# A change to a kernel

A Trainium2 kernel in raw Bass. Each change is traced through the code before it is run; then its result is given, and at the end why.

## The inputs

From the reference program:

~~~python
D_MODEL = 1024
BATCH = 1
SEQ = 1024
DEPTH = 1
CHUNK = 64
MIX_WIDTH = D_MODEL
CONV_WIDTH = MIX_WIDTH // 2
CONV_KERNEL = 31
HGRN_WIDTH = MIX_WIDTH - CONV_WIDTH
HGRN_HEAD_DIM = 128
HGRN_HEADS = HGRN_WIDTH // HGRN_HEAD_DIM
IN_WIDTH = 2 * CONV_WIDTH + 4 * HGRN_WIDTH
D_FF = -(-8 * D_MODEL // (3 * 256)) * 256
N_MOD = 6
EPS = 1e-6
kernel_name = "hymba_conformer_hgrn2_adaln_block"
_drawn_inputs = setup_inputs
def setup_inputs(seed: int = 0) -> dict:
    key = jax.random.key(seed)
    ks = jax.random.split(key, 20)
    nrm = lambda k, shape, s: jax.random.normal(k, shape, jnp.float32) * s
    gain = lambda k, shape: 1.0 + nrm(k, shape, 0.05)
    return {
        "x": nrm(ks[0], (BATCH, SEQ, D_MODEL), 1.0),
        "c": nrm(ks[1], (BATCH, D_MODEL), 1.0),
        "w_ada": nrm(ks[2], (DEPTH, D_MODEL, N_MOD * D_MODEL), D_MODEL ** -0.5),
        "b_ada": nrm(ks[3], (DEPTH, N_MOD * D_MODEL), 0.02),
        "g_pre_mix": gain(ks[4], (DEPTH, D_MODEL)),
        "g_post_mix": gain(ks[5], (DEPTH, D_MODEL)),
        "w_in": nrm(ks[6], (DEPTH, D_MODEL, IN_WIDTH), D_MODEL ** -0.5),
        "conv_w": nrm(ks[7], (DEPTH, CONV_KERNEL, CONV_WIDTH), CONV_KERNEL ** -0.5),
        "conv_b": nrm(ks[8], (DEPTH, CONV_WIDTH), 0.02),
        "conv_ln_g": gain(ks[9], (DEPTH, CONV_WIDTH)),
        "conv_ln_b": nrm(ks[10], (DEPTH, CONV_WIDTH), 0.02),
        "hgrn_lower_bounds": nrm(ks[11], (DEPTH, HGRN_WIDTH), 0.1),
        "hgrn_norm_g": gain(ks[12], (DEPTH, HGRN_HEAD_DIM)),
        "w_out": nrm(ks[13], (DEPTH, MIX_WIDTH, D_MODEL), MIX_WIDTH ** -0.5),
        "g_pre_ffn": gain(ks[14], (DEPTH, D_MODEL)),
        "g_post_ffn": gain(ks[15], (DEPTH, D_MODEL)),
        "w_ffn_in": nrm(ks[16], (DEPTH, D_MODEL, 2 * D_FF), D_MODEL ** -0.5),
        "w_ffn_out": nrm(ks[17], (DEPTH, D_FF, D_MODEL), D_FF ** -0.5),
    }
def setup_inputs(seed=0):
    import zlib
    import numpy as np
    out = dict(_drawn_inputs(seed))
    spreads = {}
    factors = {'conv_b': 6.503, 'conv_ln_g': 2.985, 'conv_ln_b': 8.0, 'hgrn_norm_g': 3.073}
    for name, (base, spread) in spreads.items():
        noise = np.random.default_rng([zlib.crc32(name.encode()), seed]).standard_normal(out[name].shape)
        drawn = base * np.exp(spread * noise) if base else spread * noise
        out[name] = __import__('jax').numpy.asarray(drawn.astype(out[name].dtype))
    for name, factor in factors.items():
        out[name] = (out[name] * factor).astype(out[name].dtype)
    return out
~~~

## The kernel

This version passes the check below. Parts that the changes do not touch are left out, as marked.

~~~python
from contextlib import ExitStack
import concourse.bass as bass
from concourse import mybir
F32 = mybir.dt.float32
F32R = mybir.dt.float32r
BF16 = mybir.dt.bfloat16
I32 = mybir.dt.int32
ALU = mybir.AluOpType
ACT = mybir.ActivationFunctionType
AX_X = mybir.AxisListType.X
ds = bass.ds
P = 128
D = 1024
S = 1024
KT = D // P
TT = S // P
HALF = 512
HALF_COLUMNS = (slice(0, HALF), slice(HALF, 2 * HALF))
QUARTERS = [slice(n * HALF // 2, (n + 1) * HALF // 2) for n in range(4)]
CHUNK = 64
TAPS = 31
HEADS = 4
# ... lines 23 to 26 left out
EPS = 1e-6
HALVES = [1, 2, 4, 8, 16, 32, 64]
RAW = 2
WS = 3
N_IN = 6 * 4
N_OUT = KT
ROW_C, ROW_BADA, ROW_GPRE1, ROWS_FIRST, ROW_GPOST1, ROW_GPRE2, ROW_GPOST2 = 0, 8, 56, 64, 64, 72, 80
ROW_CB, ROW_LNG, ROW_LNB, ROW_LB, ROW_NG, ROWS = 88, 92, 96, 100, 104, 105
CONV_KINDS = (("gate", 4), ("val", 0), ("i", 16), ("f", 12), ("q", 8))
CHUNKS = [(kind, t, base + t) for t in range(4) for kind, base in CONV_KINDS] + [("og", t, 20 + t) for t in range(4)]
SLOTS = ["VT", "VT", "DIAG", "DIAG", "S", "M"] + ["S"] * 6 + ["KDT", "KDT", "C", "C", "O", "O", "OT", "OT"]
ACT_SLOTS = ("VT", "KDT", "O", "OT")
PLACES = [1, 1, 4, 4, 7, 10, 10, 13, 16, 19, 22, 25, 28, 28, 30, 30, 33, 34, 39, 39]
PLACES_LAST = [0, 0, 3, 3, 5, 7, 7, 9, 11, 13, 15, 17, 19, 19, 21, 21, 24, 25, 30, 31]
# ... lines 41 to 48 stand in the diff
TAP_STEPS = 2 * (TAPS - len(LATE_TAPS))
TAPS_FIRST = [42, 35, 35, 42]
# ... lines 51 to 62 left out
OPERAND = [A11, A12, S3, S4, S1, A22, S2]
PRODUCT_OF = [OPERAND.index(n) for n in range(7)]
TILES = 4
# ... lines 66 to 68 left out
def weight_places():
    at = {"a0": 0, "b0": 1, "b1": 2, "a1": 3, "s1": 4, "s2": 5, "s4": 6}
    spare = 7
    made = {}
    for e in range(E0, FFT + 1):
        at["s3"] = at["b0"]
        made[e] = at
# ... lines 76 to 88 left out
class Tally:
    def __init__(self, eng, sem):
        self.eng, self.sem, self.n = eng, sem, 0
    def done(self, instruction):
        instruction.then_inc(self.sem, 1)
        self.n += 1
    def wait(self, behind=0):
        self.eng.wait_ge(self.sem, self.n - behind)
# ... lines 97 to 105 left out
    return sum(SLOTS[m] in kinds for m in range(n))
A_HEAD = slot_count(ACT_SLOTS, len(SLOTS))
# ... lines 108 to 113 stand in the diff
    w_out_d = t_in["w_out"].rearrange("l (kt p) n -> (l p) kt n", p=P)
    w_up_d = t_in["w_ffn_in"].rearrange("l (kt p) n -> (l p) kt n", p=P)
    w_down_d = t_in["w_ffn_out"].rearrange("l (f p) n -> (l p) f n", p=P)
    gg_d = nc.dram_tensor("gg_rows", (2, D), F32).ap()
    ctx = ExitStack()
    with ctx:
        def sem(name):
            return ctx.enter_context(nc.semaphore(name))
        def group(specs):
            made = []
            with ExitStack() as place:
                for name, shape, dt in specs:
                    made.append(place.enter_context(nc.sbuf_tensor(name, shape, dt)))
            return made
        def keep(name, shape, dt=F32):
            return ctx.enter_context(nc.sbuf_tensor(name, shape, dt))
        ident = keep("ident", [P, P])
        ones = keep("ones", [P, P])
# ... lines 132 to 136 left out
        vec = keep("vec", [P, ROWS])
        conv_w_col = keep("conv_w_col", [P, TAPS * CT])
        mod = keep("mod", [P, 48])
        cond = keep("cond", [P, KT])
        gs = keep("gs", [P, 2, KT])
        gg = keep("gg", [P, 2, KT])
        lb_tmp = keep("lb_tmp", [P, 4, HEADS])
        one_less_lb = keep("one_less_lb", [P, HEADS])
        ss = keep("ss", [P, 4, TT])
# ... lines 146 to 152 stand in the diff
        raw = keep("raw", [P, RAW, D])
        w_hi = keep("w_hi", [P, WS, D], F32R)
        w_lo = keep("w_lo", [P, WS, D], F32R)
        ha_hi = keep("ha_hi", [P, 4, S], F32R)
# ... lines 157 to 164 stand in the diff
            ("on", [P, TT, P], F32), ("ot", [P, HEADS, S], F32), ("y4", [P, CT, S], F32), ("og", [P, S], F32),
            ("ada", [P, 2, D], F32), ("acc", [P, D], F32), ("sg", [P, S], F32), ("u", [P, S + TAPS - 1], F32),
            ("masks_late", [P, len(HALVES), P // 2], F32), ("keys", [P, 2, HALF], F32), ("late_taps", [P, S], F32), ("late_next", [P, 2, S], F32)])
        ln_sum_, ln_sum_sq, ln_sq = sg, u[:, 0:S], ada
        wo_hi, wo_lo, x1, xs, tail_tmp = group([
            ("wo_hi", [P, N_OUT - WS, D], F32R), ("wo_lo", [P, N_OUT - WS, D], F32R), ("x1", [P, TT, D], F32),
            ("xs", [P, 4, D], F32), ("tail_tmp", [P, 2, D], F32)])
        _, early_full = group([("before_early_full", [P, 2 * (N_OUT - WS) + TT + 6, D], F32),
# ... lines 173 to 177 left out
        _, t_lo_f, _, gate = group([("before_t_lo_f", [P, TT + 2 + 6, D], F32), ("t_lo_f", [P, 3, 4, HALF], F32),
# ... lines 179 to 181 left out
        pair = [ctx.enter_context(nc.psum_tensor(f"pair{i}", [P, S], F32)) for i in range(4)]
        def bank(i):
            return pair[i // 2][:, (i % 2) * HALF:(i % 2 + 1) * HALF]
# ... lines 185 to 189 left out
        vec_turned = sem("vec_turned")
        vec_ready = sem("vec_ready")
# ... lines 192 to 204 stand in the diff
        full_act = sem("full_act")
        hi_ready = sem("hi_ready")
        h_ready = sem("h_ready")
        raw_loaded = [sem(f"raw_loaded{i}") for i in range(RAW)]
        w_split = sem("w_split")
# ... lines 210 to 355 left out
        def turn_group(g):
            return g % KT, g // KT
# ... lines 358 to 369 stand in the diff
                eng.wait_ge(s_, n)
            eng.sem_inc(passed, 1)
        block = ctx.enter_context(nc.Block())
        @block.sync
        def _(sp):
            def load(g, src, ready):
                if ready is not None:
                    apart(sp, (w_split, ready))
                sp.dma_start(raw[:, g % RAW, :] if src.shape[1] != KT else
                             raw[:, g % RAW, :].rearrange("p (kt c) -> p kt c", kt=KT), src
                             ).then_inc(raw_loaded[g % RAW], 16)
            def load_chunk(g):
                ready = g - 1 if g >= RAW else None
                if g < N_IN:
                    base = CHUNKS[g][2]
                    load(g, w_in_d[:, :, base * P:(base + 1) * P], ready)
                else:
                    n = g - N_IN
                    load(g, w_out_d[:, OUT_K[n]:OUT_K[n] + 1, :], ready)
            def load_ada(n):
# ... lines 390 to 396 left out
                t, j = divmod(n, KT)
# ... lines 398 to 420 stand in the diff
                if 0 < g < N_IN + WS - 4:
                    load_chunk(g + 4)
                for n in ada_rows(g):
                    load_ada(n + 2)
            def load_gain(call, dst):
                sp.dma_start(dst, gg_d[call:call + 1, :].to_broadcast([P, D])).then_inc(gg_loaded, 16)
# ... lines 427 to 441 left out
            def load_half(e, k):
                base = e * P + (D_FF if k[0] == "b" else 0)
                rows = slice(0, 4) if k[1] == "0" else slice(4, 8)
# ... lines 445 to 512 left out
        def _(pool):
# ... lines 514 to 554 left out
            def split_at(g):
                split(g, 16 * (g // RAW + 1), None if g < WS else g - WS + 1)
# ... lines 557 to 563 left out
            def add_late_tap(t, n):
                pool.wait_ge(late_product, len(LATE_TAPS) * t + n + 1)
                for h, cols in enumerate(HALF_COLUMNS):
                    if n > 1:
                        pool.wait_ge(late_added, LATE_SUMS * t + 2 * (n - 1) + h - 1)
                    pool.tensor_tensor(late_taps[:, cols], late_taps[:, cols], late_next[:, (n - 1) % 2, cols], ALU.add
                                       ).then_inc(late_added, 1)
            def mix_head(t):
                pool.wait_ge(act_slots, A_HEAD * (t + 1))
                pool.wait_ge(*chunk_freed(20 + t))
# ... lines 574 to 585 stand in the diff
                if g > 20:
# ... lines 587 to 726 left out
        def _(act):
            me = Tally(act, act_self)
            def root_mean_square(src, junk, col, which, count):
                me.done(act.activation(junk, src, ACT.Square, accum_out=ss[:, which, col:col + 1]))
                me.wait()
                return act.activation(rs[:, which, col:col + 1], ss[:, which, col:col + 1], ACT.Sqrt,
                                      scale=1.0 / count, bias=EPS)
            a = lambda t, n: t.rearrange("l (r c) -> (l r) c", c=P)
            act.dma_start(rows_a[ROW_C:ROW_C + KT, :], a(t_in["c"], KT)).then_inc(c_loaded, 16)
            act.dma_start(rows_a[ROW_BADA:ROW_BADA + 48, :], a(t_in["b_ada"], 48)).then_inc(first_loaded, 16)
            act.dma_start(rows_a[ROW_GPRE1:ROW_GPRE1 + KT, :], a(t_in["g_pre_mix"], KT)).then_inc(first_loaded, 16)
            for row, name, n in ((ROW_GPOST1, "g_post_mix", 8), (ROW_GPRE2, "g_pre_ffn", 8), (ROW_GPOST2, "g_post_ffn", 8),
# ... lines 739 to 741 left out
                act.dma_start(rows_a[row:row + n, :], a(t_in[name], n)).then_inc(vec_loaded, 16)
            act.dma_start(rows_b[:, :], t_in["conv_w"].rearrange("l j (t c) -> (l j t) c", c=P)).then_inc(vec_loaded, 16)
            act.wait_ge(c_turned, 1)
            act.activation(cond[:, :], bank(7)[:, 0:KT], ACT.Silu).then_inc(cond_ready, 1)
            def hi_parts(call, full, groups):
# ... lines 747 to 781 stand in the diff
                act.wait_ge(w_used, g - WS + 1)
                act.activation(w_hi[:, g % WS, :], raw[:, g % RAW, :], ACT.Copy).then_inc(hi_done, 1)
            def evacuate(g):
                kind, t, _ = CHUNKS[g]
# ... lines 786 to 797 left out
                elif kind == "f":
# ... lines 799 to 804 left out
                    act.activation(f[:, :], f[:, :], ACT.Identity, scale=one_less_lb[:, t:t + 1],
                                   bias=lb_tmp[:, 2, t:t + 1]).then_inc(fk_ready, 1)
# ... lines 807 to 879 left out
            def late_products(t, some):
                for n in some:
# ... lines 882 to 889 left out
                    act.activation(dst, u[:, j:j + S], ACT.Copy, scale=tap_weight(j, t)).then_inc(late_product, 1)
            def ln_step(piece):
                if 20 <= piece < 24:
# ... lines 893 to 898 left out
                    act.activation(ln_sq[:, t % 2, :], y4[:, t, :], ACT.Square).then_inc(ln_act, 1)
                if piece == 28:
                    act.wait_ge(ln_pe, 2)
                    act.activation(pair[2][:, :], pair[2][:, :], ACT.Ln, scale=1.0 / (CT * P), bias=EPS).then_inc(ln_act, 1)
# ... lines 903 to 909 stand in the diff
                for piece in range(0 if period else 16, 40 if period < 4 else 32):
# ... lines 911 to 931 left out
            def swish(t):
                act.wait_ge(ln_dve, CT + t + 1)
                act.activation(y4[:, t, :], y4[:, t, :], ACT.Silu, scale=vec[:, ROW_LNG + t:ROW_LNG + t + 1],
                               bias=vec[:, ROW_LNB + t:ROW_LNB + t + 1]).then_inc(ln_act, 1)
# ... lines 936 to 1031 left out
            def operands_behind(e, s):
# ... lines 1033 to 1039 left out
                first = 0 if e >= E0 else 2
                if s == first:
                    operand_high(bk, S1, u2a, (op_sum, 4 * bk + 2))
# ... lines 1043 to 1049 stand in the diff
            operand_high(0, A11, u1, u1_ready(0))
            operand_high(0, S3, s3_raw, (op_sum, 1))
# ... lines 1052 to 1086 left out
        def _(dve):
# ... lines 1088 to 1092 left out
            def other_vectors():
                dve.wait_ge(vec_turned, 2)
                me.done(dve.tensor_copy(vec[:, ROWS_FIRST:ROWS], bank(7)[:, ROWS_FIRST:ROWS]))
                me.done(dve.tensor_copy(conv_w_col[:, :], bank(7)[:, P:P + TAPS * CT]))
                me.wait()
                lbv = vec[:, ROW_LB:ROW_LB + HEADS]
                dve.tensor_tensor(lb_tmp[:, 0, :], lbv, lbv, ALU.subtract).then_inc(vec_ready, 1)
            def lower_bounds():
                dve.wait_ge(cond_ready, 2)
                me.done(dve.reciprocal(lb_tmp[:, 2, :], lb_tmp[:, 1, :]))
                me.wait()
                me.done(dve.tensor_tensor(lb_tmp[:, 3, :], lb_tmp[:, 1, :], lb_tmp[:, 2, :], ALU.mult))
                me.wait()
                me.done(dve.tensor_tensor(lb_tmp[:, 2, :], lb_tmp[:, 3, :], lb_tmp[:, 3, :], ALU.subtract))
                me.wait()
                dve.tensor_scalar(one_less_lb[:, :], lb_tmp[:, 2, :], -1.0, 1.0, ALU.mult, ALU.add).then_inc(vec_ready, 1)
            def normalise(dst, src, col, which):
# ... lines 1110 to 1195 stand in the diff
                                      ALU.subtract).then_inc(h_ready, 1)
# ... lines 1197 to 1212 stand in the diff
            dve.wait_ge(p_clear, 1)
            def gated(t):
# ... lines 1215 to 1220 left out
                dve.tensor_tensor(backwards(u[:, :], TAPS - 1 + HALF), sg[:, HALF:S].rearrange("p (i n) -> p i n", n=P),
                                  val[:, HALF:S].rearrange("p (i n) -> p i n", n=P), ALU.mult).then_inc(u_evac, 1)
# ... lines 1223 to 1376 left out
            def mix_low(n, src):
                kt = OUT_K[n]
                hi, lo = (ha_hi, ha_lo) if kt < 4 else (hb_hi, hb_lo)
# ... lines 1380 to 1391 left out
            def scaled_product(i, src, dst, count, gain=ggb):
                dve.wait_ge(tail_ss, count)
                me.done(dve.reciprocal(rs[:, 1, i:i + 1], rs[:, 1, i:i + 1]))
                me.wait()
                dve.scalar_tensor_tensor(out=dst, in0=src, scalar=rs[:, 1, i:i + 1], in1=gain[:, :],
                                         op0=ALU.mult, op1=ALU.mult).then_inc(tail_read, 1)
            def residual(i):
# ... lines 1399 to 1402 left out
                dve.wait_ge(x1_loaded[i // 2], 16)
                dve.tensor_tensor(x1[:, i, :], x1[:, i, :], tail_tmp[:, 1, :], ALU.add).then_inc(tail_done, 1)
# ... lines 1405 to 1411 stand in the diff
                if i in (4, 5):
                    modulate(1, modulated_to, range(4 * (i - 4), 4 * (i - 3)))
# ... lines 1414 to 1417 left out
            def conv_product(e):
                dve.wait_ge(gate_silu, e + 1)
                dve.wait_ge(w_used, chunk_at("U", e) + 1)
                for dst, cols in ((u2[e], slice(HALF, S)), (u1, slice(0, HALF))):
                    dve.tensor_tensor(dst[:, :], gate[:, cols], gu_pair(e, 1)[:, cols], ALU.mult).then_inc(conv_u, 1)
# ... lines 1423 to 1493 left out
            def operands_behind(e, s):
# ... lines 1495 to 1511 left out
                if s == 1:
# ... lines 1513 to 1524 stand in the diff
            dve.wait_ge(t_full, 4)
# ... lines 1526 to 1590 left out
        def _(pe):
# ... lines 1592 to 1595 left out
            pe.wait_ge(cond_ready, 1)
# ... lines 1597 to 1602 left out
            def turn_tiles(call, src, groups):
                for g in groups:
                    kt, half = turn_group(g)
                    if g >= 4:
# ... lines 1607 to 1675 stand in the diff
                for s_, (w, x) in enumerate(steps):
                    for half in range(2):
                        cols = slice(half * HALF, (half + 1) * HALF)
                        i_ = pe.matmul(dst[:, cols], w, x[:, cols], start=first and s_ == 0, stop=last and s_ == 2)
                return i_
            def project(dst, slot):
                for kt in range(KT):
                    hi, lo = (ha_hi, ha_lo) if kt < 4 else (hb_hi, hb_lo)
# ... lines 1684 to 1686 left out
            def pe_slot(t, n):
# ... lines 1688 to 1692 left out
                kind = SLOTS[n]
# ... lines 1694 to 1774 left out
            def out_tile(i, steps):
                tokens = slice(i * P, (i + 1) * P)
                for n in steps:
# ... lines 1778 to 1781 left out
                    hi, lo = (ha_hi, ha_lo) if kt < 4 else (hb_hi, hb_lo)
# ... lines 1783 to 1807 left out
                i_ = out_tile(i, range(WS))
# ... lines 1809 to 1815 stand in the diff
                w = slice(kt * P, (kt + 1) * P)
                wh, wl = w_hi[:, slot, w], w_lo[:, slot, w]
                for s_, (a, x) in enumerate([(wh, hi), (wh, lo), (wl, hi)]):
                    i_ = pe.matmul(dst[:, cols], a, x[:, kt % 4, cols], start=kt == 0 and s_ == 0,
                                   stop=kt == KT - 1 and s_ == 2)
                return i_
            def gate_up(e):
                for n in range(2):
                    g = chunk_at("GU"[n], e)
                    pe.wait_ge(w_split, g + 1)
# ... lines 1826 to 1871 left out
            def end_tile(m):
# ... lines 1873 to 1883 left out
                for n, at in enumerate((S3, A22) if i >= TILES else (A11, A12)):
                    hi, lo = op_hi[:, at, tokens], op_lo[:, at, tokens]
# ... lines 1886 to 1893 left out
            pe.wait_ge(w_split, F0 + 1)
# ... lines 1895 to 1897 left out
            pe.wait_ge(w_split, F0 + 2)
            pe.wait_ge(tail_read, TT)
            for kt in range(KT):
                if kt == 3:
                    turn_tiles(1, xs, range(8, 11))
                project_part(pair[1], (F0 + 1) % WS, kt, 0)
# ... lines 1904 to 1910 stand in the diff
                        i_.then_inc(w_used, 1)
# ... lines 1912 to 1926 left out
def kernel(**inputs):
# ... lines 1928 to 1931 left out
    def late_turns_backwards(a):
        a = np.array(a).reshape(2, 4, P, D)
        a[1] = a[1, :, ::-1].copy()
        return a.reshape(1, S, D)
    arrays, t_in = {}, {}
    for name, shape in _SHAPES:
        a = np.ascontiguousarray(inputs[name])
# ... lines 1939 to 1944 stand in the diff
    build(nc, t_in, out)
    result = run_bass_kernel_spmd(nc, [arrays], core_ids=[0])
    return late_turns_backwards(result.results[0]["out"])
~~~

## The check

Each version is built for the chip and then run in the instruction-level simulator with its race detector on. The run must end, and the outputs must be finite and agree with the reference within bounds. A version can fail by a data race, a semaphore race, a deadlock, NaN or inf, wrong values, a read of memory that it has not written, or a refusal by the build. The simulator fills memory that was never written with NaN and refuses most reads of bytes that still belong to an earlier tile. The race detector takes semaphore waits and drains, with what follows from them, as order. Queue order serves between TensorE's matmuls and transposes, except in the row-tile case below; on another engine it does not order a compute instruction's write after an earlier compute instruction's read, whatever the distance. It also counts as data races, when nothing orders them, two engines on one PSUM bank and 32-partition quadrant, reads included; two matmuls from different row tiles of one tiling mode into one bank and quadrant; and two Pool instructions in which different Q7 cores both read or both write the same 16 partitions, the cores being counted from each operand's start partition. A wait on an engine's compute instruction covers its earlier compute instructions. Most reads of SBUF or PSUM bytes last written under another tensor's name are refused, padding included.

## Change 1, to the kernel above

~~~diff
--- before.py
+++ after.py
@@ -41,8 +41,10 @@
 KEYS_FOR = {2: 4, 4: 6, 6: 7, 7: 8, 8: 9, 9: 10, 10: 11}
 U_AT = 16
 OUT_HIGH = 5
-ADA_RING = 3
-GROUPS = [(0, 0), (1, 0), (0, 1), (1, 1)] + [(kt, half) for kt in range(2, KT) for half in range(2)]
+BLOCKS = [[0], [1], [2, 3], [4, 5], [6, 7]]
+BLOCK_OF = [b for b, kts in enumerate(BLOCKS) for _ in kts]
+ROWS_ACT = 5
+H0 = KT + 1
 M_SLOT = 5
 LATE_TAPS = range(27, 31)
 LATE_SUMS = 2 * (len(LATE_TAPS) - 1)
@@ -108,6 +110,7 @@
 D_HEAD = len(SLOTS) - A_HEAD
 def build(nc, t_in, out):
     x_d = t_in["x"].rearrange("a (i p) d -> (a p) i d", p=P)
+    xt_d = t_in["xt"].rearrange("a (kt p) s -> (a p) kt s", p=P)
     out_d = out.rearrange("a (i p) d -> (a p) i d", p=P)
     w_ada_d = t_in["w_ada"].rearrange("l (kt p) n -> (l p) kt n", p=P)
     w_in_d = t_in["w_in"].rearrange("l (kt p) n -> (l p) kt n", p=P)
@@ -146,7 +149,6 @@
         rs = keep("rs", [P, 4, TT])
         ggb_r, = group([("ggb_r", [P, D], F32R)])
         ggb = keep("ggb", [P, D])
-        full0 = ggb[:, :].rearrange("p (s n) -> p s n", s=2)
         scale_bias = keep("scale_bias", [P, KT])
         raw_r, w_hi_f, w_lo_f = group([("raw_r", [P, RAW, D], F32R), ("w_hi_f", [P, WS, D], F32),
                                        ("w_lo_f", [P, WS, D], F32)])
@@ -157,8 +159,10 @@
         ha_lo = keep("ha_lo", [P, 4, S], F32R)
         hb_hi = keep("hb_hi", [P, 4, S], F32R)
         hb_lo = keep("hb_lo", [P, 4, S], F32R)
-        x0, ada0, acc0 = group([("x0", [P, TT, D], F32), ("ada0", [P, ADA_RING, KT, 2, 2 * P], F32),
-                                      ("acc0", [P, 2, 2, 4 * P], F32)])
+        x0, ada0, _, acc0, root0 = group([("x0", [P, KT, S], F32), ("ada0", [P, 2 * KT * D], F32),
+                                          ("before_acc0", [P, D + HALF], F32), ("acc0", [P, 2, 2, 4 * P], F32),
+                                          ("root0", [P, S], F32)])
+        squared = (w_hi_f[:, 2, :], w_lo_f[:, 2, :])
         qk, f, tt, vt, v, pmat, kdt, state, on, ot, y4, og, ada, acc, sg, u, masks_late, keys, late_taps, late_next = group([
             ("qk", [P, 2, S], F32), ("f", [P, S], F32), ("tt", [P, S], F32), ("vt", [P, S], F32),
             ("v", [P, TT, P], F32), ("pmat", [P, TT, P], F32), ("kdt", [P, TT, P], F32), ("state", [P, TT, P], F32),
@@ -192,13 +196,20 @@
         cond_ready = sem("cond_ready")
         x_loaded = [sem(f"x_loaded{i}") for i in range(TT)]
         x1_loaded = [sem(f"x1_loaded{i}") for i in range(4)]
-        ada0_loaded = [sem(f"ada0_loaded{i}") for i in range(KT)]
+        ada0_loaded = [sem(f"ada0_loaded{i}") for i in range(2 * len(BLOCKS))]
+        ada0_product = sem("ada0_product")
+        ada0_added = sem("ada0_added")
         acc_ready = sem("acc_ready")
-        full0_ready = sem("full0_ready")
+        sq_ready = sem("sq_ready")
+        ss_summed = sem("ss_summed")
+        root_ready = sem("root_ready")
+        x0_scaled = sem("x0_scaled")
+        h0_hi = sem("h0_hi")
+        h0_ready = sem("h0_ready")
+        first_split = sem("first_split")
         mod0_ready = sem("mod0_ready")
         mod0_summed = sem("mod0_summed")
         mod_ready = sem("mod_ready")
-        ss_ready = sem("ss_ready")
         xs_ready = sem("xs_ready")
         turned = sem("turned")
         full_ready = sem("full_ready")
@@ -358,12 +369,28 @@
         def out_pair(i):
             return pair[i + 2 if i < 2 else i % 2]
         def modulated(call, g):
-            return full_act if g % 2 else full_ready, 8 * (call - 1) + g // 2 + 1
+            return full_act if g % 2 else full_ready, g // 2 + 1
         def modulated_to(g):
             kt = g % KT
             return early_full[:, kt // 4, kt % 4, :] if g < KT else quarter_sum(kt // 4)[:, kt % 4, :]
-        def group_bank(g):
-            return bank(4 + g % 4)
+        def ada_block(b):
+            n = len(BLOCKS[b]) * P
+            first = 2 * KT * P * BLOCKS[b][0]
+            return ada0[:, first:first + 2 * KT * n].rearrange("p (j s n) -> p j s n", j=KT, s=2)
+        def ada_row(b, j):
+            return ada_block(b)[:, j, :, :].rearrange("p s n -> p (s n)")
+        def acc_of(b, n):
+            return acc0[:, b % 2, n, 0:2 * len(BLOCKS[b]) * P]
+        def mod_bank(kt):
+            return bank(4 + (kt + 3) % 4 if kt else 6)
+        def rows_added(b):
+            return (ROWS_ACT - 1) * b
+        def h0_count(kt, half):
+            return half + 1 if kt == 0 else kt + 2
+        def high_of(kt):
+            return (ha_hi if kt < 4 else hb_hi)[:, kt % 4, :]
+        def low_of(kt):
+            return (ha_lo if kt < 4 else hb_lo)[:, kt % 4, :]
         passed = sem("passed")
         def apart(eng, *waits):
             for s_, n in waits:
@@ -398,23 +425,21 @@
                 sp.dma_start(ada[:, n % 2, :], w_ada_d[:, j, (t + 2) * D:(t + 3) * D]).then_inc(ada_loaded[n % 2], 16)
             columns = w_ada_d[:, :, 0:2 * D].rearrange("p j (s n) -> p j s n", s=2)
             def load_block(b):
-                if b >= ADA_RING:
-                    sp.wait_ge(acc_ready, b - ADA_RING + 1)
+                first, n = BLOCKS[b][0] * P, len(BLOCKS[b]) * P
                 for q in range(4):
                     rows, s_ = slice(q // 2 * 4, q // 2 * 4 + 4), q % 2
-                    sp.dma_start(ada0[:, b % ADA_RING, rows, s_, :], columns[:, rows, s_, b * 2 * P:(b + 1) * 2 * P]
+                    sp.dma_start(ada_block(b)[:, rows, s_, :], columns[:, rows, s_, first:first + n]
                                  ).then_inc(ada0_loaded[2 * b + q // 2], 16)
             load_block(0)
-            for i in range(TT):
-                if i == 4:
-                    for g in range(RAW):
-                        load_chunk(g)
-                sp.dma_start(x0[:, i, :], x_d[:, i, :]).then_inc(x_loaded[i], 16)
-            for b in range(1, 4):
+            for i in range(KT):
+                sp.dma_start(x0[:, i, :], xt_d[:, i, :]).then_inc(x_loaded[i], 16)
+            for g in range(RAW):
+                load_chunk(g)
+            for b in range(1, len(BLOCKS)):
                 load_block(b)
             for g in range(RAW, 5):
                 load_chunk(g)
-            sp.wait_ge(h_ready, 16)
+            sp.wait_ge(h0_ready, H0)
             load_ada(0)
             load_ada(1)
             for g in range(N_IN):
@@ -574,12 +599,28 @@
                 for cols in QUARTERS:
                     i_ = pool.tensor_tensor(ot[:, t, cols], ot[:, t, cols], og[:, cols], ALU.mult)
                 i_.then_inc(mix_ready, 1)
-            for g in range(2):
-                split_at(g)
-            pool.wait_ge(acc_ready, KT // 2)
+            def split_quarter(g, q):
+                pool.wait_ge(raw_loaded[g], 16)
+                cols = QUARTERS[q] if q < 4 else None
+                hi, lo, src = w_hi[:, g, cols], w_lo[:, g, cols], raw[:, g, cols]
+                me.done(pool.tensor_copy(hi, src))
+                me.wait()
+                pool.tensor_tensor(lo, src, hi, ALU.subtract).then_inc(w_split if q == 3 else first_split, 1)
+            def add_rows(b):
+                made = ROWS_ACT * (b - 1)
+                for n, (to, by) in enumerate(((0, 1), (2, 3), (0, 4), (0, 2))):
+                    pool.wait_ge(ada0_product, made + max(to, by) + 1)
+                    if n > 1:
+                        pool.wait_ge(ada0_added, rows_added(b - 1) + n)
+                    pool.tensor_tensor(ada_row(b, to), ada_row(b, to), ada_row(b, by), ALU.add).then_inc(ada0_added, 1)
+            for b in range(1, len(BLOCKS)):
+                for g in range(2):
+                    split_quarter(g, b - 1)
+                add_rows(b)
+            pool.wait_ge(acc_ready, len(BLOCKS))
             split_at(2)
+            pool.wait_ge(h0_ready, H0)
             mask_late()
-            pool.wait_ge(h_ready, 16)
             me.wait()
             pool.memset(pmat[:, :, :], 0.0).then_inc(p_clear, 1)
             for g in range(N_IN):
@@ -747,35 +788,52 @@
                 for g in groups:
                     kt, half = turn_group(g)
                     if g % 2:
-                        act.wait_ge(turned, 16 * call + g + 1)
+                        act.wait_ge(turned, g + 1)
                         if g > 1:
-                            act.wait_ge(h_ready, 16 * call + g - 1)
+                            act.wait_ge(h_ready, g - 1)
                         act.activation(full(g), bank(4 * call + g % 4), ACT.Identity, scale=gs[:, call, kt:kt + 1],
                                        bias=mod[:, 24 * call + kt:24 * call + kt + 1]).then_inc(full_act, 1)
                     act.wait_ge(*modulated(call, g))
                     dst = (ha_hi if kt < 4 else hb_hi)[:, kt % 4, half * HALF:(half + 1) * HALF]
                     act.activation(dst, full(g), ACT.Copy).then_inc(hi_ready, 1)
-            def squares(tiles):
-                for i in tiles:
-                    act.wait_ge(x_loaded[i], 16)
-                    root_mean_square(x0[:, i, :], w_hi[:, 2, :], i, 0, D).then_inc(ss_ready, 1)
-            def full_and_high(g):
-                kt, half = GROUPS[g]
-                act.wait_ge(turned, g + 1)
-                if g >= 2:
-                    act.wait_ge(h_ready, g - 1)
-                act.activation(full0[:, g % 2, :], group_bank(g), ACT.Identity, scale=gs[:, 0, kt:kt + 1],
-                               bias=mod[:, kt:kt + 1]).then_inc(full0_ready, 1)
-                act.wait_ge(full0_ready, g + 1)
-                dst = (ha_hi if kt < 4 else hb_hi)[:, kt % 4, half * HALF:(half + 1) * HALF]
-                act.activation(dst, full0[:, g % 2, :], ACT.Copy).then_inc(hi_ready, 1)
-            squares(range(TT))
-            for g in range(16):
-                full_and_high(g)
-                if g == 3:
-                    act.wait_ge(vec_ready, 2)
-                    act.activation(lb_tmp[:, 1, :], lb_tmp[:, 0, :], ACT.Exp).then_inc(cond_ready, 1)
-                    act.preload_act_table_set("sigmoid_and_others")
+            act.preload_act_table_set("natural_log_exp_and_others")
+            for kt in range(KT):
+                act.wait_ge(x_loaded[kt], 16)
+                if kt >= 2:
+                    act.wait_ge(ss_summed, kt - 1)
+                act.activation(squared[kt % 2], x0[:, kt, :], ACT.Square).then_inc(sq_ready, 1)
+            act.wait_ge(ss_summed, KT)
+            for cols in HALF_COLUMNS:
+                me.done(act.activation(pair[2][:, cols], pair[2][:, cols], ACT.Ln, scale=1.0 / D, bias=EPS))
+            for n, cols in enumerate(HALF_COLUMNS):
+                me.wait(behind=1 - n)
+                act.activation(root0[:, cols], pair[2][:, cols], ACT.Exp, scale=-0.5).then_inc(root_ready, 1)
+            def row_products(b):
+                for j in range(ROWS_ACT):
+                    act.wait_ge(ada0_loaded[2 * b + j // 4], 32)
+                    act.activation(ada_row(b, j), ada_row(b, j), ACT.Copy, scale=cond[:, j:j + 1]
+                                   ).then_inc(ada0_product, 1)
+            def first_high(kt, cols, scaled):
+                act.wait_ge(x0_scaled, scaled)
+                act.activation(high_of(kt)[:, cols], x0[:, kt, cols], ACT.Identity, bias=mod[:, kt:kt + 1]
+                               ).then_inc(h0_hi, 1)
+            def whole_high(kt):
+                first_high(kt, slice(0, S), kt + 2)
+            act.wait_ge(vec_ready, 2)
+            act.activation(lb_tmp[:, 1, :], lb_tmp[:, 0, :], ACT.Exp).then_inc(cond_ready, 1)
+            for half, cols in enumerate(HALF_COLUMNS):
+                first_high(0, cols, half + 1)
+            row_products(1)
+            act.preload_act_table_set("sigmoid_and_others")
+            row_products(2)
+            whole_high(1)
+            whole_high(2)
+            row_products(3)
+            whole_high(3)
+            whole_high(4)
+            row_products(4)
+            for kt in range(5, KT):
+                whole_high(kt)
             act.wait_ge(vec_ready, 3)
             def high(g):
                 act.wait_ge(raw_loaded[g % RAW], 16 * (g // RAW + 1))
@@ -903,7 +961,7 @@
                     act.wait_ge(ln_act, CT + 1)
                     act.activation(pair[2][:, :], pair[2][:, :], ACT.Exp, scale=-0.5).then_inc(ln_act, 1)
                     act.preload_act_table_set("silu_and_others")
-            act.wait_ge(h_ready, 16)
+            act.wait_ge(h0_ready, H0)
             evacuate(0)
             high(WS)
             for period in range(5):
@@ -1043,7 +1101,7 @@
                     operand_high(bk, S4, u1, (op_sum, 4 * bk + 4))
                 if s == first + 1:
                     operand_high(bk, S2, s3_raw, (op_sum, 4 * bk + 3))
-            act.wait_ge(h_ready, 32)
+            act.wait_ge(h_ready, 16)
             silu_gate(0)
             act.wait_ge(x1_stored, 16 * TT)
             token_high(3, quarter_sum(1), t_hi[:, 0, :, :])
@@ -1110,86 +1168,88 @@
                 me.done(dve.reciprocal(rs[:, which, col:col + 1], rs[:, which, col:col + 1]))
                 me.wait()
                 return dve.tensor_scalar(dst, src, rs[:, which, col:col + 1], None, ALU.mult)
-            def sum_rows(b, rows):
-                for j in rows:
-                    src = ada0[:, b % ADA_RING, j, :, :].rearrange("p s n -> p (s n)")
-                    dst = acc0[:, b % 2, j % 2, :]
+            def sum_first():
+                for j in range(KT):
                     if j % 4 == 0:
-                        dve.wait_ge(ada0_loaded[2 * b + j // 4], 32)
+                        dve.wait_ge(ada0_loaded[j // 4], 32)
                     if j < 2:
-                        i_ = dve.tensor_scalar(dst, src, cond[:, j:j + 1], None, ALU.mult)
+                        i_ = dve.tensor_scalar(acc_of(0, j), ada_row(0, j), cond[:, j:j + 1], None, ALU.mult)
                     else:
                         me.wait(behind=1)
-                        i_ = dve.scalar_tensor_tensor(out=dst, in0=src, scalar=cond[:, j:j + 1], in1=dst,
-                                                      op0=ALU.mult, op1=ALU.add)
+                        i_ = dve.scalar_tensor_tensor(out=acc_of(0, j % 2), in0=ada_row(0, j), scalar=cond[:, j:j + 1],
+                                                      in1=acc_of(0, j % 2), op0=ALU.mult, op1=ALU.add)
                     me.done(i_)
-                if rows[-1] == KT - 1:
-                    me.wait()
-                    dve.tensor_tensor(acc0[:, b % 2, 0, :], acc0[:, b % 2, 0, :], acc0[:, b % 2, 1, :], ALU.add
-                                      ).then_inc(acc_ready, 1)
+                me.wait()
+                dve.tensor_tensor(acc_of(0, 0), acc_of(0, 0), acc_of(0, 1), ALU.add).then_inc(acc_ready, 1)
+            def sum_block(b):
+                dve.wait_ge(ada0_loaded[2 * b + 1], 32)
+                dve.wait_ge(ada0_added, rows_added(b))
+                for j in range(ROWS_ACT, KT):
+                    before = ada_row(b, 0)
+                    if j > ROWS_ACT:
+                        me.wait()
+                        before = acc_of(b, 0)
+                    i_ = dve.scalar_tensor_tensor(out=acc_of(b, 0), in0=ada_row(b, j), scalar=cond[:, j:j + 1],
+                                                  in1=before, op0=ALU.mult, op1=ALU.add)
+                    if j < KT - 1:
+                        me.done(i_)
+                i_.then_inc(acc_ready, 1)
             def scale_shift(kt):
                 dve.wait_ge(mod0_summed, kt + 1)
-                sums = bank(4 + 2 * (kt % 2))
+                sums = mod_bank(kt)
                 dve.scalar_tensor_tensor(out=gs[:, 0, kt:kt + 1], in0=sums[:, 1:2], scalar=scale_bias[:, kt:kt + 1],
-                                         in1=vec[:, ROW_GPRE1 + kt:ROW_GPRE1 + kt + 1], op0=ALU.add, op1=ALU.mult)
+                                         in1=vec[:, ROW_GPRE1 + kt:ROW_GPRE1 + kt + 1], op0=ALU.add, op1=ALU.mult
+                                         ).then_inc(mod0_ready, 1)
                 dve.tensor_tensor(mod[:, kt:kt + 1], sums[:, 0:1], vec[:, ROW_BADA + kt:ROW_BADA + kt + 1], ALU.add
                                   ).then_inc(mod0_ready, 1)
-            def low_half(g):
-                kt, half = GROUPS[g]
-                dve.wait_ge(hi_ready, g + 1)
-                cols = slice(half * HALF, (half + 1) * HALF)
-                hi, lo = (ha_hi, ha_lo) if kt < 4 else (hb_hi, hb_lo)
-                dve.tensor_tensor(lo[:, kt % 4, cols], full0[:, g % 2, :], hi[:, kt % 4, cols], ALU.subtract
-                                  ).then_inc(h_ready, 1)
-            def normalise_x(i):
-                dve.wait_ge(ss_ready, i + 1)
-                normalise(x0[:, i, :], x0[:, i, :], i, 0).then_inc(xs_ready, 1)
+            def scale_x(kt, cols=slice(0, S)):
+                dve.wait_ge(mod0_ready, 2 * kt + 2)
+                dve.scalar_tensor_tensor(out=x0[:, kt, cols], in0=x0[:, kt, cols], scalar=gs[:, 0, kt:kt + 1],
+                                         in1=root0[:, cols], op0=ALU.mult, op1=ALU.mult).then_inc(x0_scaled, 1)
+            def first_low(kt, cols=slice(0, S), highs=None):
+                dve.wait_ge(h0_hi, highs or kt + 2)
+                dve.scalar_tensor_tensor(out=low_of(kt)[:, cols], in0=x0[:, kt, cols], scalar=mod[:, kt:kt + 1],
+                                         in1=high_of(kt)[:, cols], op0=ALU.add, op1=ALU.subtract).then_inc(h0_ready, 1)
             dve.wait_ge(consts_ready, 2)
             dve.wait_ge(cond_ready, 1)
-            sum_rows(0, range(KT))
-            for i in range(4):
-                normalise_x(i)
+            sum_first()
             scale_shift(0)
+            other_vectors()
+            for half, cols in enumerate(HALF_COLUMNS):
+                dve.wait_ge(root_ready, half + 1)
+                scale_x(0, cols)
+            for half, cols in enumerate(HALF_COLUMNS):
+                first_low(0, cols, half + 1)
+            sum_block(1)
             scale_shift(1)
-            normalise_x(4)
-            other_vectors()
-            for i in range(5, TT):
-                normalise_x(i)
-            low_half(0)
-            low_half(1)
-            sum_rows(1, range(2))
-            low_half(2)
-            sum_rows(1, range(2, 4))
-            low_half(3)
-            sum_rows(1, range(4, KT))
-            sum_rows(2, range(2))
+            scale_x(1)
+            first_low(1)
+            sum_block(2)
             scale_shift(2)
+            scale_x(2)
             scale_shift(3)
-            sum_rows(2, range(2, 6))
-            low_half(4)
-            sum_rows(2, range(6, KT))
-            low_half(5)
-            sum_rows(3, range(2))
-            low_half(6)
+            scale_x(3)
+            first_low(2)
+            sum_block(3)
+            first_low(3)
             scale_shift(4)
-            sum_rows(3, range(2, 4))
-            low_half(7)
+            scale_x(4)
             scale_shift(5)
-            sum_rows(3, range(4, 6))
-            low_half(8)
-            sum_rows(3, range(6, KT))
-            low_half(9)
-            low_half(10)
+            scale_x(5)
+            first_low(4)
+            sum_block(4)
+            first_low(5)
             scale_shift(6)
-            low_half(11)
+            scale_x(6)
             scale_shift(7)
-            for g in range(12, 16):
-                low_half(g)
+            scale_x(7)
+            first_low(6)
+            first_low(7)
             lower_bounds()
             def modulate(call, full, groups):
                 def lo(g):
                     kt, half = turn_group(g)
-                    dve.wait_ge(hi_ready, 16 * call + g + 1)
+                    dve.wait_ge(hi_ready, g + 1)
                     cols = slice(half * HALF, (half + 1) * HALF)
                     hi = (ha_hi if kt < 4 else hb_hi)[:, kt % 4, cols]
                     dve.tensor_tensor((ha_lo if kt < 4 else hb_lo)[:, kt % 4, cols], full(g), hi,
@@ -1197,16 +1257,16 @@
                 for g in groups:
                     kt, half = turn_group(g)
                     if g % 2 == 0:
-                        dve.wait_ge(turned, 16 * call + g + 1)
+                        dve.wait_ge(turned, g + 1)
                         if g >= 2:
-                            dve.wait_ge(h_ready, 16 * call + g - 1)
+                            dve.wait_ge(h_ready, g - 1)
                         dve.tensor_scalar(full(g), bank(4 * call + g % 4), gs[:, call, kt:kt + 1],
                                           mod[:, 24 * call + kt:24 * call + kt + 1], ALU.mult, ALU.add
                                           ).then_inc(full_ready, 1)
                     if g > groups[0]:
                         lo(g - 1)
                 lo(groups[-1])
-            dve.wait_ge(h_ready, 16)
+            dve.wait_ge(h0_ready, H0)
             me.done(dve.memset(u[:, 0:TAPS - 1], 0.0))
             me.wait()
             dve.wait_ge(consts_ready, 3)
@@ -1405,7 +1465,7 @@
             def next_norm(i):
                 dve.wait_ge(x1_ss, i + 1)
                 if i >= 4:
-                    dve.wait_ge(turned, 16 + 8)
+                    dve.wait_ge(turned, 8)
                 normalise(xs[:, i % 4, :], x1[:, i, :], i, 3).then_inc(xs_ready, 1)
             for i in range(TT):
                 residual(i)
@@ -1513,12 +1573,12 @@
                     operand_low(bk, S1, u2a)
                 if s == 2:
                     operand_low(bk, S4, u1)
-            dve.wait_ge(h_ready, 32)
+            dve.wait_ge(h_ready, 16)
             difference(quarter_sum(3), quarter_sum(0), early_full[:, 0, :, :])
             difference(quarter_sum(0), quarter_sum(1), quarter_sum(0))
             dve.wait_ge(t_full, 1)
             difference(quarter_sum(1), quarter_sum(1), quarter_sum(3))
-            dve.wait_ge(turned, 32)
+            dve.wait_ge(turned, 16)
             dve.wait_ge(t_full, 3)
             difference(t_lo_f[:, 2, :, :], early_full[:, 1, :, :], quarter_sum(1))
             conv_product(0)
@@ -1607,69 +1667,64 @@
                         pe.wait_ge(*modulated(call, g - 4))
                     for i in range(4):
                         tile = 4 * half + i
-                        pe.wait_ge(xs_ready, TT * call + tile + 1)
+                        pe.wait_ge(xs_ready, tile + 1)
                         i_ = pe.transpose(bank(4 * call + g % 4)[:, i * P:(i + 1) * P],
                                           src[:, tile % src.shape[1], kt * P:(kt + 1) * P], ident[:, :])
                     i_.then_inc(turned, 1)
             def mod_sums(kt):
-                pe.wait_ge(acc_ready, kt // 2 + 1)
-                if kt >= 2:
-                    pe.wait_ge(full0_ready, 2 * kt - 3)
+                b = BLOCK_OF[kt]
+                pe.wait_ge(acc_ready, b + 1)
                 for s_ in range(2):
-                    first = s_ * 2 * P + kt % 2 * P
-                    i_ = pe.matmul(bank(4 + 2 * (kt % 2))[:, s_:s_ + 1], acc0[:, kt // 2 % 2, 0, first:first + P],
+                    first = (s_ * len(BLOCKS[b]) + kt - BLOCKS[b][0]) * P
+                    i_ = pe.matmul(mod_bank(kt)[:, s_:s_ + 1], acc0[:, b % 2, 0, first:first + P],
                                    ones[:, 0:1], start=True, stop=True)
                 i_.then_inc(mod0_summed, 1)
-            def turn_x(g):
-                kt, half = GROUPS[g]
-                if half == 0:
-                    pe.wait_ge(mod0_ready, kt + 1)
-                if g >= 4:
-                    pe.wait_ge(full0_ready, g - 3)
-                for i in range(4):
-                    pe.wait_ge(xs_ready, 4 * half + i + 1)
-                    i_ = pe.transpose(group_bank(g)[:, i * P:(i + 1) * P], x0[:, 4 * half + i, kt * P:(kt + 1) * P],
-                                      ident[:, :])
-                i_.then_inc(turned, 1)
-            def project_group(g):
-                kt, half = GROUPS[g]
-                cols = slice(half * HALF, (half + 1) * HALF)
+            def square_sums(kt):
+                pe.wait_ge(sq_ready, kt + 1)
+                for cols in HALF_COLUMNS:
+                    i_ = pe.matmul(pair[2][:, cols], ones[:, :], squared[kt % 2][:, cols], start=kt == 0, stop=kt == KT - 1)
+                i_.then_inc(ss_summed, 1)
+            def project_group(kt, halves):
                 w = slice(kt * P, (kt + 1) * P)
-                hi, lo = (ha_hi, ha_lo) if kt < 4 else (hb_hi, hb_lo)
-                pe.wait_ge(h_ready, g + 1)
                 for n in range(2):
-                    if g == 0:
-                        pe.wait_ge(w_split, n + 1)
-                    for s_, (a, b) in enumerate([(w_hi, hi), (w_hi, lo), (w_lo, hi)]):
-                        i_ = pe.matmul(pair[n][:, cols], a[:, n, w], b[:, kt % 4, cols], start=kt == 0 and s_ == 0,
-                                       stop=kt == KT - 1 and s_ == 2)
-                    if g == 2 * KT - 1:
+                    if kt % 2 == 0 and halves[0] == 0:
+                        if kt < 6:
+                            pe.wait_ge(first_split, kt + n + 1)
+                        else:
+                            pe.wait_ge(w_split, n + 1)
+                    for s_, (a, x) in enumerate([(w_hi, high_of(kt)), (w_hi, low_of(kt)), (w_lo, high_of(kt))]):
+                        for half in halves:
+                            cols = HALF_COLUMNS[half]
+                            i_ = pe.matmul(pair[n][:, cols], a[:, n, w], x[:, cols], start=kt == 0 and s_ == 0,
+                                           stop=kt == KT - 1 and s_ == 2)
+                    if kt == KT - 1:
                         i_.then_inc(w_used, 1)
+            for kt in range(4):
+                square_sums(kt)
             mod_sums(0)
-            mod_sums(1)
-            turn_x(0)
-            turn_x(1)
+            for kt in range(4, 6):
+                square_sums(kt)
             pe.wait_ge(vec_loaded, 16 * VEC_LOADS)
             pe.wait_ge(vec_ready, 1)
             pe.transpose(bank(7)[:, 0:ROWS], rows_a[:, :], ident[0:ROWS, 0:ROWS])
             pe.transpose(bank(7)[:, P:P + TAPS * CT], rows_b[:, :], ident[0:TAPS * CT, 0:TAPS * CT]).then_inc(vec_turned, 1)
-            turn_x(2)
-            pe.wait_ge(vec_ready, 2)
-            turn_x(3)
-            for g in range(3):
-                project_group(g)
+            for kt in range(6, KT):
+                square_sums(kt)
+            for half in range(2):
+                pe.wait_ge(h0_ready, half + 1)
+                project_group(0, (half,))
+            mod_sums(1)
             mod_sums(2)
             mod_sums(3)
-            project_group(3)
-            turn_x(4)
-            turn_x(5)
-            turn_x(6)
-            for g in range(4, 16):
-                project_group(g)
-                if g % 2 == 0 and g // 2 + 2 < KT:
-                    mod_sums(g // 2 + 2)
-                if g + 3 < 16:
-                    turn_x(g + 3)
+            for kt in range(1, KT):
+                if kt == 3:
+                    mod_sums(4)
+                    mod_sums(5)
+                if kt == 5:
+                    mod_sums(6)
+                    mod_sums(7)
+                pe.wait_ge(h0_ready, h0_count(kt, 1))
+                project_group(kt, (0, 1))
             def split_product(dst, slot, w_cols, x_hi, x_lo, first, last):
                 wh, wl = w_hi[:, slot, w_cols], w_lo[:, slot, w_cols]
                 steps = [(wh, x_hi), (wh, x_lo), (wl, x_hi)]
@@ -1809,7 +1864,7 @@
             i_.then_inc(ring_free, 1)
             for i in (TT - 2, TT - 1):
                 out_tile(i, range(WS, N_OUT)).then_inc(w_used, 1)
-            pe.wait_ge(h_ready, 16 + 8)
+            pe.wait_ge(h_ready, 8)
             def project_part(dst, slot, kt, half):
                 cols = slice(half * HALF, (half + 1) * HALF)
                 hi, lo = (ha_hi, ha_lo) if kt < 4 else (hb_hi, hb_lo)
@@ -1904,7 +1959,7 @@
                 if kt % 4 == 3:
                     turn_tiles(1, xs, [11 + kt // 4])
             for kt in range(KT):
-                pe.wait_ge(h_ready, 16 + 8 + kt + 1)
+                pe.wait_ge(h_ready, 8 + kt + 1)
                 for n in range(2):
                     i_ = project_part(pair[n], (F0 + n) % WS, kt, 1)
                     if kt == KT - 1:
@@ -1939,6 +1994,8 @@
         assert a.shape == shape, (name, a.shape)
         if name == "x":
             a = late_turns_backwards(a)
+            arrays["in_xt"] = np.ascontiguousarray(a.transpose(0, 2, 1))
+            t_in["xt"] = nc.dram_tensor("in_xt", (1, D, S), F32, kind="ExternalInput").ap()
         arrays[f"in_{name}"] = a
         t_in[name] = nc.dram_tensor(f"in_{name}", a.shape, mybir.dt.from_np(a.dtype), kind="ExternalInput").ap()
     out = nc.dram_tensor("out", (1, S, D), F32, kind="ExternalOutput").ap()
~~~

### Trace

1. The hunks, in order.
- Constants: `ADA_RING` and `GROUPS` go. `BLOCKS`, `BLOCK_OF`, `ROWS_ACT=5` and `H0=9` come.
- DRAM: `xt_d` is a transposed x.
- SBUF: `full0` goes. `ada0` grows to 16384 floats. `before_acc0`, `root0` and `squared` appear.
- Semaphores: `ada0_loaded` becomes ten, nine new ones come, and `full0_ready` and `ss_ready` go.
- Helpers: `modulated`, `ada_block`, `mod_bank` (banks 4 to 7) and `h0_count`.
- SP: all blocks are loaded without a ring, and later loads wait for `h0_ready`.
- Pool: quarter splits, `add_rows`, and a later `mask_late`.
- ACT: squares, Ln/Exp in `pair[2]`, row products, and highs.
- DVE: `sum_first`, `sum_block`, `scale_x`, `first_low`.
- The second normalisation's counts lose 16, or 8 for `xs_ready`.
- PE: `square_sums` and `project_group(kt, halves)`.
- Host: `in_xt`.

2. Layout. The early group holds x0 at 0..8192 floats, ada0 at 8192..24576, the gap at 24576..26112, acc0 at 26112..28160 and root0 at 28160..29184. The mixing group sums to 29150 floats, plus a little padding. Its peak against the new one differs by about 130 bytes. Several kept tensors and other groups are left out, so the total cannot be formed. The growth is at most small.

3. Do the blocks tile ada0? `first = 2 * KT * P * BLOCKS[b][0]` gives 0, 2048, 4096, 8192, 12288. The sizes are 2048, 2048, 4096, 4096, 4096, so the end is 16384. Each of q = 0..3 fills four rows of one s. Two DMAs raise `ada0_loaded[2b+q//2]` to 32, and that is the value waited for.

4. Row sums. ACT multiplies rows 0..4 of block b in place, and `ada0_product` reaches 5b. Pool at b=1 does four adds:
- (0,1) waits product 2.
- (2,3) waits 4.
- (0,4) waits 5 and added 2.
- (0,2) waits added 3.

Every dependent add waits for its source. At b=4 `made`=15 and the added count ends at 16 = `rows_added(4)`. DVE waits for exactly that, and for the second half's load, before rows 5..7. Its chain j=5,6,7 has `me.wait()` before j=6 and j=7.

5. Is acc0 overwritten while PE reads it?
- Block 2 writes acc0[0] after `scale_shift(0)` waited `mod0_summed` 1.
- Block 3 writes acc0[1] after `scale_shift(1)`.
- Block 4 writes acc0[0] after `scale_shift(3)`, which follows both of block 2's sums.

The same waits order DVE's own earlier reads. The matmul offset for kt=3 is (s*2+1)*128, inside 512 columns.

6. PSUM banks. `mod_bank` gives 6,4,5,6,7,4,5,6. Squares accumulate in banks 4 and 5, while `mod_sums(0)` uses bank 6 and the vector transposes use bank 7. Could `mod_sums(1)` in bank 4 meet ACT's Exp? It waits `acc_ready` 2, made by `sum_block(1)`, which stands on DVE after both `root_ready` waits.
Bank 7 at kt=4 waits `acc_ready` 4, after `other_vectors` read it. Kt=5 in bank 4, kt=6 in bank 5 and kt=7 in bank 6 each wait on an `acc_ready` issued after DVE read the former contents. In the pair (2,3), DVE may read bank 5 while PE writes bank 6. The Trainium skill's PSUM page forbids only the same bank and quadrant, so this is clean.

7. Squares. ACT writes `squared[kt % 2]`. For kt=2 it waits `ss_summed` 1, and for kt=7 it waits 6. PE reads the same `w_hi_f`/`w_lo_f` names. Later `split_at(2)` writes `w_hi[:,2]` after `acc_ready` 5, which follows the root and thus all eight square sums. PE starts at kt=0 and stops at kt=7 in each bank.
Ln goes in two halves. The first Exp waits `behind=1`, the second waits fully. The matrix of ones puts each token's sum on all partitions, so root0 = (sum/1024+eps)^-0.5, as needed.

8. Is `ones` written before `square_sums(0)`? Earlier its first read followed `acc_ready`, and DVE had `dve.wait_ge(consts_ready, 2)`. Now `sq_ready` comes before it in `square_sums(0)`, and ACT's printed lines wait on no constant. The PE lines that turn c precede this and need `ident`, but PE lines 1592 to 1595 and 1597 to 1602 are left out, and so is the order in which the constants are made. This ordering cannot be decided from print and remains the open risk.

9. Scale and split of x. `scale_shift` increments `mod0_ready` twice, and `scale_x(kt)` waits 2kt+2. x0_scaled is 1 and 2 for the halves of kt=0, then kt+2, ending at 9. ACT's highs wait those same values and raise `h0_hi` alike. `first_low` waits kt+2, so it also sees its own x0 write through ACT. Its value is (x0+mod)-high, and the three-product split is kept. In-place scaling over ACT's Square reads is ordered by `root_ready`.

10. Deadlock walk.
- DVE's `other_vectors` needs PE's transposes. Those need `acc_ready` 1, squares 4 and 5, and `vec_ready` 1, none behind it.
- `sum_block(1)` needs Pool and ACT's `row_products(1)`, which follows the two first highs. DVE has already scaled for those.
- `first_low(1)` needs `whole_high(1)`, behind `row_products(2)`, which needs loads only.
- Middle: `sum_block(3)` needs `row_products(3)` behind `whole_high(2)`, which needs x0_scaled 4, already issued.
- `scale_shift(4)` needs `mod_sums(4)`, on PE after projections 1 and 2, which want `h0_ready` 3 and 4. `first_low(2)` precedes it.
- `sum_block(4)` needs `whole_high(4)`, waiting x0_scaled 6, made earlier.
- `scale_shift(6)` needs projection 4, which wants `h0_ready` 6, met by `first_low(4)`.
- The last is `first_low(7)`, giving 9 = H0.

No cycle appears.

11. Weight quarters. `first_split` runs 1..6 as g0,g1 for q=0,1,2. PE waits kt+n+1: 1,2, then 3,4, then 5,6. At kt=6 it waits `w_split` 1,2. Each quarter's 256 columns cover two kt. SP reloads raw slot 0 only after `w_split` 1, behind all four quarter reads. Chunk 4 waits `w_split` 3, but all ada blocks are already issued ahead of it. `w_used` rises by two at kt=7, as before.

12. Handing memory over. `mask_late`, pmat, ada, u and ACT's first evacuation all follow `h0_ready` 9. That implies ACT (h0_hi 9), Pool (added 16), PE (`mod0_summed` 8) and DVE are finished with the early group.

13. Second normalisation. Only call 1 now uses `turned`, `hi_ready`, `h_ready` and `xs_ready`. `turned` ends at 16, `h_ready` at 16, `xs_ready` at 8. Among the changed waits are 8, 16, 8+kt+1, tile+1, `g + 1` and `g - 1`. Uses inside left-out lines are unseen.

14. Host. The backward token order is applied before `transpose(0, 2, 1)`, so xt has the same token order as the x used by the residual. The eight `x_loaded` semaphores serve KT=8 tiles.

15. Weighing. No printed line fails. The riskiest new accesses are PE's early `ones` read, resting on unseen waits, and acc0's reuse, closed by `dve.wait_ge(mod0_summed, kt + 1)`. The forecast is a pass. If it fails, a race on `ones` is likeliest.

Verdict before the run: it passes the check (chance of passing: 77 in 100).

### Result

The version passed the check. It also gave the right result on a Trainium2 chip.

## Why change 1 passed

A near version failed with a data race:

~~~text
PsumBankConflict: PSUM bank conflict (core 0): DVE READ(pair3) and the earlier PE WRITE(pair3) both use PSUM bank 6, partitions 0-31, and nothing orders them: the earlier instruction is PE instruction #40 and engine DVE is only synchronized with PE instructions through #38.
Prior Instruction I-6574 :  PE Matmult out=[dt.float32@pair3_set+7:[[1024, 128], [1, 1]]] in=[dt.float32@ones_set:[[128, 128], [1, 1]], dt.float32@acc0_set+384:[[2048, 128], [1, 128]]] start_tensor_calc=True stop_tensor_calc=True tile_size=(128, 128) tile_position=(0, 0)  update:S[mod0_summed]++1
[cut]
~~~

From that version to this one:

~~~diff
--- before.py
+++ after.py
@@ -382,4 +382,6 @@
         def acc_of(b, n):
             return acc0[:, b % 2, n, 0:2 * len(BLOCKS[b]) * P]
+        def mod_bank(kt):
+            return bank(4 + (kt + 3) % 4 if kt else 6)
         def rows_added(b):
             return (ROWS_ACT - 1) * b
@@ -1195,5 +1197,5 @@
             def scale_shift(kt):
                 dve.wait_ge(mod0_summed, kt + 1)
-                sums = bank(6)[:, 2 * kt:2 * kt + 2]
+                sums = mod_bank(kt)
                 dve.scalar_tensor_tensor(out=gs[:, 0, kt:kt + 1], in0=sums[:, 1:2], scalar=scale_bias[:, kt:kt + 1],
                                          in1=vec[:, ROW_GPRE1 + kt:ROW_GPRE1 + kt + 1], op0=ALU.add, op1=ALU.mult
@@ -1675,5 +1677,5 @@
                 for s_ in range(2):
                     first = (s_ * len(BLOCKS[b]) + kt - BLOCKS[b][0]) * P
-                    i_ = pe.matmul(bank(6)[:, 2 * kt + s_:2 * kt + s_ + 1], acc0[:, b % 2, 0, first:first + P],
+                    i_ = pe.matmul(mod_bank(kt)[:, s_:s_ + 1], acc0[:, b % 2, 0, first:first + P],
                                    ones[:, 0:1], start=True, stop=True)
                 i_.then_inc(mod0_summed, 1)
~~~

The place most easily broken is the PSUM handover of the modulation sums. `mod_sums(2)` and `mod_sums(3)` run back to back on PE behind the same `acc_ready` 3. `scale_shift(2)` waits only for `mod0_summed` 3, so DVE may read the kt=2 sums while PE writes those of kt=3.

The near version kept all sums in `bank(6)[:, 2 * kt + s_:2 * kt + s_ + 1]`. Its message names column 7 and `acc0_set+384`. For kt=3, s_=1 the code gives 2·3+1=7 and (1·2+3−2)·128=384. PE #40 is thus the second matmul of kt=3, while DVE is ordered only through #38. The DVE read is likely the one in `scale_shift(2)`, since the message does not print it. Different columns do not help: the check counts bank and 32-partition quadrant, as the Trainium skill's PSUM page also rules.

`return bank(4 + (kt + 3) % 4 if kt else 6)` gives banks 6,4,5,6,7,4,5,6. The pairs sharing a block become 5/6, 7/4 and 5/6. Each reuse of a bank waits for an `acc_ready` that DVE issues after its earlier read: kt=3 needs 3, after `scale_shift(0)`; kt=7 needs 5, after `scale_shift(3)`. Bank 4 at kt=1 needs `acc_ready` 2, after both `root_ready` waits.

The trace in hindsight. The forecast was right. Step 6 decided it: it computed the eight banks, found that DVE may read bank 5 while PE writes bank 6, and tied the reuses it named to an `acc_ready`. These are the lines whose lack broke the near version. Step 8 left open who orders PE's early read of `ones`, and steps 2 and 13 left the space total and unseen count uses open, all resting on left-out lines. The pass settles these for the checker; the correct chip result agrees but does not by itself prove the absence of a race.

To carry over. When small matmul results are read by another engine while PE goes on to the next ones, check that each pair that can overlap lies in different PSUM banks or 32-partition quadrants, and that each bank's reuse is ordered after the earlier read, for example by a wait on that read or on a later compute instruction of its engine; disjoint columns of one bank and quadrant are not enough.
